# A change to a kernel

A Trainium2 kernel in raw Bass. Each change is traced through the code before it is run; then its result is given, and at the end why.

## The inputs

From the reference program:

~~~python
D_MODEL = 2048
BATCH = 1
SEQ = 256
DEPTH = 1
D_MIX = D_MODEL
D_CONF = D_MIX // 2
D_SC = D_MIX - D_CONF
CONF_KERNEL = 31
SC_KERNEL = 3
D_IN_PROJ = 2 * D_CONF + 3 * D_SC
PEER_HEADS = 8
N_KEYS = 128
N_EXPERTS = N_KEYS * N_KEYS
D_KEY = 256
D_HALF = D_KEY // 2
TOPK_HALF = 16
TOPK = 16
TOKEN_BLOCK = 128
LN_EPS = 1e-5
DEEPNORM_ALPHA = (2.0 * DEPTH) ** 0.25
DEEPNORM_BETA = (8.0 * DEPTH) ** -0.25
kernel_name = 'hybrid_conformer_shortconv_peer_layer'
_drawn_inputs = setup_inputs
def setup_inputs(seed: int = 0) -> dict:
    key = jax.random.key(seed)
    ks = jax.random.split(key, 20)
    f32 = jnp.float32
    L = DEPTH
    def nrm(k, shape, scale):
        return jax.random.normal(k, shape, f32) * scale
    return {
        'x': jax.random.normal(ks[0], (BATCH, SEQ, D_MODEL), f32),
        'w_in': nrm(ks[1], (L, D_MODEL, D_IN_PROJ), D_MODEL ** -0.5),
        'b_in': nrm(ks[2], (L, D_IN_PROJ), 0.02),
        'conf_conv_w': nrm(ks[3], (L, CONF_KERNEL, D_CONF), CONF_KERNEL ** -0.5),
        'conf_conv_b': nrm(ks[4], (L, D_CONF), 0.02),
        'conf_ln_g': 1.0 + nrm(ks[5], (L, D_CONF), 0.02),
        'conf_ln_b': nrm(ks[6], (L, D_CONF), 0.02),
        'sc_conv_w': nrm(ks[7], (L, SC_KERNEL, D_SC), SC_KERNEL ** -0.5),
        'sc_conv_b': nrm(ks[8], (L, D_SC), 0.02),
        'w_out': nrm(ks[9], (L, D_MIX, D_MODEL), D_MIX ** -0.5 * DEEPNORM_BETA),
        'b_out': nrm(ks[10], (L, D_MODEL), 0.02),
        'ln1_g': 1.0 + nrm(ks[11], (L, D_MODEL), 0.02),
        'ln1_b': nrm(ks[12], (L, D_MODEL), 0.02),
        'w_q': nrm(ks[13], (L, D_MODEL, PEER_HEADS * D_KEY), D_MODEL ** -0.5),
        'sub_keys': nrm(ks[14], (L, PEER_HEADS, 2, N_KEYS, D_HALF), D_HALF ** -0.5),
        'peer_u': nrm(ks[15], (L, N_EXPERTS, D_MODEL), D_MODEL ** -0.5),
        'peer_v': nrm(ks[16], (L, N_EXPERTS, D_MODEL), DEEPNORM_BETA),
        'ln2_g': 1.0 + nrm(ks[17], (L, D_MODEL), 0.02),
        'ln2_b': nrm(ks[18], (L, D_MODEL), 0.02),
    }
def setup_inputs(seed=0):
    import zlib
    import numpy as np
    out = dict(_drawn_inputs(seed))
    spreads = {}
    factors = {'conf_ln_g': 2.901, 'conf_ln_b': 3.508, 'sc_conv_b': 2.734, 'ln2_g': 2.826, 'ln2_b': 2.842}
    for name, (base, spread) in spreads.items():
        noise = np.random.default_rng([zlib.crc32(name.encode()), seed]).standard_normal(out[name].shape)
        drawn = base * np.exp(spread * noise) if base else spread * noise
        out[name] = __import__('jax').numpy.asarray(drawn.astype(out[name].dtype))
    for name, factor in factors.items():
        out[name] = (out[name] * factor).astype(out[name].dtype)
    return out
~~~

## The kernel

This version passes the check below. Parts that the changes do not touch are left out, as marked.

~~~python
import concourse.bass as bass
from concourse import mybir
from contextlib import ExitStack
P = 128
T = 256
TB = T // P
D = 2048
KT = D // P
HALF = KT // 2
CONF_TILES = 8
SC_TILES = 8
TAPS = 31
SC_TAPS = 3
HEADS = 8
TOPK = 16
N_KEYS = 128
DCH = 512
NCH = D // DCH
GROUP = 4
GROUPS = N_KEYS // GROUP
QUARTER = 32
GROUPS_Q = QUARTER // GROUP
BATCH = 8
PARTS = 3
ALPHA = 2.0 ** 0.25
EPS = 1e-5
RAW = 4
SPLIT = 4
LEAD = 3
HLEAD = LEAD + 1
AHEAD = 6
UP_FIRST = 8
UP_LOOPS = 8
U_CONF = 0
U_SC = U_CONF + 2 * 2 * CONF_TILES
U_OUT = U_SC + 3 * 2 * SC_TILES
U_Q = U_OUT + NCH * HALF
U_PRE = U_Q + 2 * 2 * HEADS
U_MAIN = U_PRE + AHEAD * GROUP * 2
STEP = 4
GSTEP = GROUP * STEP
U_TAIL = U_MAIN + (GROUPS - AHEAD) * GSTEP
U_END = U_TAIL + AHEAD * 2 * GROUP
X1_ORDER = [(0, 0), (0, 1), (0, 2), (1, 0), (1, 1), (0, 3), (1, 2), (1, 3)]
X1_HALF = 5
LN2_VECTOR = [(0, 0), (0, 1), (1, 0), (1, 1), (1, 2)]
LN2_POOL = [(0, 3), (0, 2), (1, 3)]
PC_B = 0
PC_CW = PC_B + 2 * CONF_TILES + 3 * SC_TILES
PC_CB = PC_CW + CONF_TILES * TAPS
PC_LG = PC_CB + CONF_TILES
PC_LB = PC_LG + CONF_TILES
PC_SW = PC_LB + CONF_TILES
PC_SB = PC_SW + SC_TILES * SC_TAPS
PC_END = PC_SB + SC_TILES
def build(nc, x_t, x_nat, w_in, w_out, w_q, u_w, v_w, params, sub_keys, b_out, ln1_g, ln1_b, ln2_g, ln2_b, out):
# ... lines 57 to 60 left out
    ALU = mybir.AluOpType
    ACT = mybir.ActivationFunctionType
    AX = mybir.AxisListType
    ds = bass.ds
    ctx = ExitStack()
    with ctx:
        def sb(name, shape, dt, where=ctx):
            return where.enter_context(nc.sbuf_tensor(name, shape, dt))
        def sem(name):
            return ctx.enter_context(nc.semaphore(name))
# ... lines 71 to 75 left out
        acc = sb("acc", [P, TB, D], f32)
        iota = sb("iota", [P, P], f32)
        iota_t = sb("iota_t", [P, P, BATCH], bf16)
        ident = sb("ident", [P, P], f32)
        stats = sb("stats", [P, TB, NCH, 6], f32)
        mv = sb("mv", [P, TB, 2], f32)
        rstd = sb("rstd", [P, TB, 1], f32)
        early = ExitStack()
        keys = sb("keys", [P, 2 * HEADS * N_KEYS], f32, early)
        xt_raw = sb("xt_raw", [P, KT, T], f32, early)
        prm = sb("prm", [P, PC_END], f32, early)
        apad = sb("apad", [P, CONF_TILES, TAPS - 1 + T], f32, early)
        cacc = sb("cacc", [P, 2, CONF_TILES, T], f32, early)
        mix_hi = sb("mix_hi", [P, KT, T], f32r, early)
# ... lines 90 to 104 left out
        tab2 = sb("tab2", [P, T], bf16)
        gate_t = sb("gate_t", [P, PARTS, T], bf16)
        gate_r = sb("gate_r", [P, T], f32)
# ... lines 108 to 127 left out
        sel = sb("sel", [P, 3, TB, HEADS, TOPK], f32, route)
# ... lines 129 to 133 left out
        bank = [ctx.enter_context(nc.psum_tensor(f"bank{i}", [P, DCH], f32)) for i in range(8)]
        y_banks = [[bank[6], bank[7]], [bank[4], bank[5]], [bank[1], bank[3]], [bank[0], bank[2]]]
        def x1_bank(b, d):
            return bank[d if b else NCH + d]
# ... lines 138 to 183 left out
        sel_done = sem("sel_done")
        sel_tr = sem("sel_tr")
        tabs_copied = sem("tabs_copied")
        tabs_done = sem("tabs_done")
# ... lines 188 to 194 left out
        cf_done = sem("cf_done")
        chi_done = sem("chi_done")
        clo_done = sem("clo_done")
        acc_done = sem("acc_done")
        ln2_in = sem("ln2_in")
        ln2_rstd = sem("ln2_rstd")
        pool_ln = sem("pool_ln")
        fin = sem("fin")
        fin_pool = sem("fin_pool")
        y0_done = sem("y0_done")
        v0_done = sem("v0_done")
        out_done = sem("out_done")
        block = ctx.enter_context(nc.Block())
        PER_HEAD = 2 * 11 + 2 + 12
        def batches(g, j):
            if isinstance(g, int) and g == 0:
                for r in range(2):
                    n = 2 * j + r
                    yield n + T // BATCH, QUARTER, QUARTER, BATCH * n, n % 2
            else:
                q = (g + 1) // GROUPS_Q + 1
                n = GROUP * ((g + 1) % GROUPS_Q) + j
                yield GROUP * (g + 1) + j + T // BATCH, QUARTER * q, QUARTER * (q % 2), BATCH * n, j % 2
        def wait_lo(engine, u, slot_u):
            slot = slot_u % SPLIT
            engine.wait_ge(lo_done[slot], u - slot + SPLIT)
        def vector_takes(u):
            if U_Q <= u < U_PRE + 2 * UP_FIRST:
                return u % SPLIT == 0 and u != U_Q
            return u % 2 == 0
        @block.sync
        def _(sp):
            def load(slot, src, u=None):
                if u is not None:
                    wait_lo(sp, u - RAW, slot)
                sp.dma_start(raw[:, slot, :], src).then_inc(raw_in[slot], 16)
            def load_x(c):
                sp.dma_start(xt_raw[:, 4 * c:4 * c + 4, :], x_t[:, 4 * c:4 * c + 4, :]).then_inc(xt_in[c], 16)
            load(0, w_in[0])
            load_x(0)
            load_x(1)
            load(1, w_in[1])
            load_x(2)
            load_x(3)
            load(2, w_in[2])
            load(3, w_in[3])
            def stream(src, base, first, end):
                with sp.Fori(first // RAW, end // RAW) as i:
                    for s in range(RAW):
                        load(s, src[RAW * i + s], base + RAW * i + s)
            stream(w_in, 0, RAW, 4 * RAW)
            sp.dma_start(acc[:, :, :], x_nat.rearrange("(b p) d -> p b d", p=P)).then_inc(xn_in, 16)
            stream(w_in, 0, 4 * RAW, 7 * RAW)
            sp.dma_start(bo[:, :], b_out.to_broadcast([P, D])).then_inc(bo_in, 16)
            stream(w_in, 0, 7 * RAW, 10 * RAW)
            sp.dma_start(keys[:, :], sub_keys).then_inc(keys_in, 16)
            stream(w_in, 0, 10 * RAW, U_OUT)
            stream(w_out, U_OUT, 0, U_Q - U_OUT)
            for dst, src in ((ln_g, ln1_g), (ln_b, ln1_b)):
                sp.dma_start(dst, src.to_broadcast([P, D])).then_inc(ln1_in, 16)
            stream(w_q, U_Q, 0, U_PRE - U_Q)
            stream(u_w, U_PRE, 0, U_MAIN - U_PRE)
            with sp.Fori(0, (U_TAIL - U_MAIN) // STEP) as i:
                for s in range(STEP):
                    load(s, v_w[2 * i + s] if s < 2 else u_w[2 * AHEAD * GROUP + 2 * i + s - 2],
                         U_MAIN + STEP * i + s)
            with sp.Fori(0, (U_END - U_TAIL) // RAW) as i:
                for s in range(RAW):
                    load(s, v_w[2 * GROUP * (GROUPS - AHEAD) + RAW * i + s], U_TAIL + RAW * i + s)
            sp.wait_ge(cf_done, 24 * GROUP)
            for dst, src in ((ln2g, ln2_g), (ln2b, ln2_b)):
                sp.dma_start(dst, src.to_broadcast([P, D])).then_inc(ln2_in, 16)
            for n, (b, d) in enumerate(LN2_VECTOR):
                sp.wait_ge(fin, n + 1)
                sp.dma_start(out[b * P:(b + 1) * P, d * DCH:(d + 1) * DCH],
                             acc[:, b, d * DCH:(d + 1) * DCH]).then_inc(out_done, 16)
            sp.wait_ge(out_done, 16 * NCH * TB)
        @block.gpsimd
        def _(pool):
            nc.gpsimd.iota(iota[:, :], [[1, P]], base=0, channel_multiplier=0,
                           allow_small_or_imprecise_dtypes=True).then_inc(iota_done, 1)
            pool.wait_ge(iota_done, 1)
            nc.gpsimd.tensor_copy(iota_t[:, :, :], iota[:, :].unsqueeze(2).to_broadcast([P, P, BATCH]))\
                .then_inc(iota_done, 1)
            nc.gpsimd.memset(ident[:, :], 0.0).then_inc(pool_done, 1)
            nc.gpsimd.memset(ones[:, :], 1.0 / (CONF_TILES * P)).then_inc(pool_done, 1)
            nc.gpsimd.memset(apad[:, :, 0:TAPS - 1], 0.0).then_inc(pool_done, 1)
            nc.gpsimd.memset(scpad[:, 0:SC_TAPS - 1], 0.0).then_inc(pool_done, 1)
            pool.wait_ge(pool_done, 4)
            nc.gpsimd.affine_select(out=ident[:, :], in_=ident[:, :], compare_op=ALU.not_equal, fill=1.0,
                                    base=0, pattern=[[-1, P]], channel_multiplier=1).then_inc(pool_done, 1)
            def stream_rest(first, end):
                assert first % RAW == 0 and end % RAW == 0
                with pool.Fori(first // RAW, end // RAW) as i:
                    for s in range(RAW):
                        if not vector_takes(end - RAW + s):
                            pool.wait_ge(hi_done, RAW * i + s + 1)
                            nc.gpsimd.tensor_tensor(w_lo[s][:, :], raw[:, s, :], w_hi[s][:, :].bitcast(f32),
                                                    ALU.subtract).then_inc(lo_done[s], SPLIT)
            stream_rest(0, U_Q)
            pool.wait_ge(hi_done, U_Q + 1)
            nc.gpsimd.tensor_tensor(w_lo[0][:, :], raw[:, 0, :], w_hi[0][:, :].bitcast(f32),
                                    ALU.subtract).then_inc(lo_done[0], SPLIT)
            stream_rest(U_Q, U_PRE + 2 * UP_FIRST)
            stream_rest(U_PRE + 2 * UP_FIRST, U_END)
            pool.wait_ge(ln2_in, 32)
            for n, (b, d) in enumerate(LN2_POOL):
                pool.wait_ge(ln2_rstd, b + 1)
                sl = slice(d * DCH, (d + 1) * DCH)
                nc.gpsimd.tensor_scalar(acc[:, b, sl], acc[:, b, sl], mv[:, b, 0:1], rstd[:, b, :],
                                        ALU.subtract, ALU.mult).then_inc(pool_ln, 1)
                pool.wait_ge(pool_ln, 2 * n + 1)
                nc.gpsimd.tensor_tensor(acc[:, b, sl], acc[:, b, sl], ln2g[:, sl], ALU.mult).then_inc(pool_ln, 1)
                pool.wait_ge(pool_ln, 2 * n + 2)
                nc.gpsimd.tensor_tensor(acc[:, b, sl], acc[:, b, sl], ln2b[:, sl], ALU.add).then_inc(fin_pool, 1)
        @block.scalar
        def _(act):
            act.dma_start(prm[:, :], params).then_inc(prm_in, 16)
            def hi(u, slot_u):
                act.wait_ge(raw_in[slot_u % RAW], 16 // RAW * (u - slot_u % RAW) + 16)
                if not isinstance(u, int) or u >= SPLIT:
                    act.wait_ge(used, USED0 + u - (SPLIT - 1))
                nc.scalar.activation(w_hi[slot_u % SPLIT][:, :], raw[:, slot_u % RAW, :], ACT.Copy).then_inc(hi_done, 1)
            def x_hi(c):
                act.wait_ge(xt_in[c], 16)
                nc.scalar.activation(xt_hi[:, 4 * c:4 * c + 4, :], xt_raw[:, 4 * c:4 * c + 4, :],
                                     ACT.Copy).then_inc(xhi_done, 1)
            hi(0, 0)
            x_hi(0)
# ... lines 324 to 330 left out
            with act.Fori(0, CONF_TILES // 2) as i:
                for b in range(2):
# ... lines 333 to 338 left out
                    nc.scalar.activation(sig[:, b, :], bank[2 + b][:, 0:T], ACT.Sigmoid,
                                         bias=prm[:, ds(PC_B + 2 * t + 1, 1)]).then_inc(sig_done, 1)
                    hi(u + HLEAD + 3, U_CONF + 4 * b + HLEAD + 3)
            for s in range(2):
                hi(U_SC + HLEAD + s, U_SC + HLEAD + s)
            with act.Fori(0, SC_TILES // 4) as i:
                for b in range(4):
# ... lines 346 to 351 left out
                    nc.scalar.activation(hval[:, b % 2, :], bank[2 + b % 2][:, 0:T], ACT.Identity,
                                         bias=prm[:, ds(PC_B + 2 * CONF_TILES + 3 * t + 1, 1)]).then_inc(h_done, 1)
                    for s in range(5, 8):
                        hi(u + HLEAD + s, U_SC + 6 * b + HLEAD + s)
                    act.wait_ge(sc_step, 5 * t + 5)
                    nc.scalar.activation(mix_hi[:, ds(CONF_TILES + t, 1), :].rearrange("p a t -> p (a t)"), smix[:, :],
                                         ACT.Copy).then_inc(s_hi_done, 1)
            def stream_hi(first, n):
                for u in range(first, first + n):
                    hi(u, u)
# ... lines 362 to 370 left out
            for h in range(2):
                for t in range(4 * h, 4 * h + 4):
                    nc.scalar.activation(cacc[:, 1, t, :], cacc[:, 0, t, :], ACT.Silu,
                                         bias=prm[:, PC_LB + t:PC_LB + t + 1],
                                         scale=prm[:, PC_LG + t:PC_LG + t + 1]).then_inc(silu_done, 1)
                act.wait_ge(silu_done, 4 * h + 4)
                nc.scalar.activation(mix_hi[:, 4 * h:4 * h + 4, :], cacc[:, 1, 4 * h:4 * h + 4, :],
                                     ACT.Copy).then_inc(a_hi_done, 1)
                stream_hi(o + 13 + h, 1)
            stream_hi(o + 15, 13)
            act.wait_ge(ln_var, 1)
            nc.scalar.activation(rstd[:, 0, :], mv[:, 0, 1:2], ACT.Sqrt).then_inc(ln_std, 1)
            stream_hi(o + 28, 4)
            act.wait_ge(ln_var, 2)
            nc.scalar.activation(rstd[:, 1, :], mv[:, 1, 1:2], ACT.Sqrt).then_inc(ln_std, 1)
            for n, (b, d) in enumerate(X1_ORDER):
                act.wait_ge(x1_tr, n + 1)
# ... lines 388 to 390 left out
            with act.Fori(0, HEADS // 2) as i:
                for b in range(4):
# ... lines 393 to 396 left out
                    act.wait_ge(s_ready, SC0 + t)
                    nc.scalar.activation(q_t[b % 2][:, :], bank[b % 2][:, 0:T], ACT.Copy).then_inc(qt_done, 1)
                    hi(u + HLEAD + 1, U_Q + 2 * b + HLEAD + 1)
            def gelu(c, bank_no, u_next, again=True):
                act.wait_ge(used, USED0 + u_next)
                if again:
                    act.wait_ge(clo_done, c - AHEAD * GROUP + 1)
                nc.scalar.activation(stash[:, ds(c % (AHEAD * GROUP), 1), :].rearrange("p a t -> p (a t)"),
                                     bank[bank_no][:, 0:T], ACT.Gelu).then_inc(gelu_done, 1)
            def gates_out(m, slot, t0, b):
                act.wait_ge(g_done, m + 1)
                nc.scalar.activation(gates[:, ds(slot, QUARTER), ds(t0, BATCH)].rearrange("p e t -> p t e"),
                                     bank[2 + b][:, :].rearrange("p (t w e) -> p t w e", w=2, e=QUARTER)[:, :, 0, :],
                                     ACT.Copy).then_inc(gates_up, 1)
            def coef_hi(c, r, j):
                act.wait_ge(cf_done, c + 1)
                nc.scalar.activation(c_hi[r][:, j, :],
                                     stash[:, ds(c % (AHEAD * GROUP), 1), :].rearrange("p a t -> p (a t)"),
                                     ACT.Copy).then_inc(chi_done, 1)
            for c in range(UP_FIRST):
                stream_hi(U_PRE + 2 * c + HLEAD, 2)
                if c == 3:
                    act.wait_ge(rt_exp_in, 1)
                    nc.scalar.activation(sel[:, 2], sel[:, 2], ACT.Exp).then_inc(rt_exp, 1)
                gelu(c, c % 2, U_PRE + 2 * c + 2, False)
            act.wait_ge(sel_tr, 1)
            nc.scalar.activation(gate_t[:, 0, :], bank[5][:, 0:T], ACT.Copy).then_inc(tabs_copied, 1)
            with act.Fori(0, UP_LOOPS) as i:
                u = U_PRE + 2 * UP_FIRST + 4 * i + HLEAD
                ur = U_PRE + 2 * UP_FIRST + HLEAD
                for n in range(4):
                    m = 4 * i + n
                    gates_out(m, 0, BATCH * m, n % 2)
                    hi(u + n, ur + n)
                    if n % 2:
                        gelu(UP_FIRST + 2 * i + n // 2, n // 2, u - HLEAD + n + 1, False)
            for c in range(GROUP):
                coef_hi(c, 0, c)
            def group(g, par, ups, builds):
                for j in range(GROUP):
                    if ups:
                        u, ur = U_MAIN + GSTEP * g + STEP * j, U_MAIN + STEP * j
                    else:
                        u, ur = U_TAIL + 2 * GROUP * (g - GROUPS + AHEAD) + 2 * j, U_TAIL + 2 * j
                    if not (isinstance(g, int) and g == GROUPS - 1):
                        coef_hi(GROUP * (g + 1) + j, (par + 1) % 2, j)
                    n = STEP if ups else 2
                    for s in range(n):
                        if s == n - 1 and builds:
                            for m, _, slot, t0, r in batches(g, j):
                                gates_out(m, slot, t0, r)
                        if not (isinstance(u, int) and u + HLEAD + s >= U_END):
                            hi(u + HLEAD + s, ur + HLEAD + s)
                    if ups:
                        gelu(GROUP * (g + AHEAD) + j, j % 2, u + STEP)
# ... lines 452 to 456 left out
                group(g, g % 2, True, False)
            with act.Fori((GROUPS - AHEAD) // 2, GROUPS // 2 - 1) as p:
                for b in range(2):
                    group(2 * p + b, b, False, False)
            for g in range(GROUPS - 2, GROUPS):
                group(g, g % 2, False, False)
            for b in range(TB):
                act.wait_ge(ln_var, TB + b + 1)
                nc.scalar.activation(rstd[:, b, :], mv[:, b, 1:2], ACT.Sqrt).then_inc(ln_std, 1)
            for n, (b, d) in enumerate(LN2_POOL):
                act.wait_ge(fin_pool, n + 1)
                act.dma_start(out[b * P:(b + 1) * P, d * DCH:(d + 1) * DCH],
                              acc[:, b, d * DCH:(d + 1) * DCH]).then_inc(out_done, 16)
        @block.vector
        def _(dve):
            tt = nc.vector.tensor_tensor
            ts = nc.vector.tensor_scalar
            stt = nc.vector.scalar_tensor_tensor
            def lo(u, slot_u):
                if vector_takes(slot_u):
                    dve.wait_ge(hi_done, u + 1)
                    tt(w_lo[slot_u % SPLIT][:, :], raw[:, slot_u % RAW, :], w_hi[slot_u % SPLIT][:, :].bitcast(f32),
                       ALU.subtract).then_inc(lo_done[slot_u % SPLIT], SPLIT)
            def stream_lo(first, n):
                for u in range(first, first + n):
                    lo(u, u)
# ... lines 483 to 485 left out
            def x_lo(c):
                dve.wait_ge(xhi_done, c + 1)
                tt(xt_lo[:, 4 * c:4 * c + 4, :], xt_raw[:, 4 * c:4 * c + 4, :],
                   xt_hi[:, 4 * c:4 * c + 4, :].bitcast(f32), ALU.subtract).then_inc(xlo_done, 1)
            lo(0, 0)
            for c in range(4):
# ... lines 492 to 495 left out
            def tap(t, k, first_wait):
                a = apad[:, ds(t, 1), k:k + T]
                w = prm[:, ds(PC_CW + TAPS * t + k, 1)]
                s = cacc[:, k % 2, ds(t, 1), :]
                dve.wait_ge(taps_done, TAPS0 + first_wait)
                if k == 0:
                    i = ts(s, a, w, prm[:, ds(PC_CB + t, 1)], ALU.mult, ALU.add)
                elif k == 1:
                    i = ts(s, a, w, None, ALU.mult)
                else:
                    i = stt(s, a, w, s, ALU.mult, ALU.add)
                i.then_inc(taps_done, 1)
            chain = [0]
            def link(ins):
                chain[0] += 1
                ins.then_inc(ln_chain, 1)
                return chain[0]
            def chunk(b, d):
                return acc[:, b, d * DCH:(d + 1) * DCH]
            def add_chunk(b, d, psum):
                return link(tt(chunk(b, d), psum[:, :], chunk(b, d), ALU.add))
            def chunk_stats(b, d, added):
                dve.wait_ge(ln_chain, added)
                return link(nc.vector.bn_stats(stats[:, b, d, :], chunk(b, d)))
            def moments(b):
                dve.wait_ge(ln_chain, chain[0])
                dve.wait_ge(ln_chain, link(nc.vector.bn_aggr(mv[:, b, :],
                                                             stats[:, b, :, :].rearrange("p c s -> p (c s)"))))
                nc.vector.tensor_scalar_add(mv[:, b, 1:2], mv[:, b, 1:2], EPS).then_inc(ln_var, 1)
            def inverse(b, count):
                dve.wait_ge(ln_std, count)
                return link(nc.vector.reciprocal(rstd[:, b, :], rstd[:, b, :]))
            def centre(b, d, g):
                return link(stt(chunk(b, d), chunk(b, d), mv[:, b, 0:1], g[:, d * DCH:(d + 1) * DCH],
                                ALU.subtract, ALU.mult))
            def scale(b, d, b_, needs, done):
                dve.wait_ge(ln_chain, needs)
                stt(chunk(b, d), chunk(b, d), rstd[:, b, :], b_[:, d * DCH:(d + 1) * DCH],
                    ALU.mult, ALU.add).then_inc(done, 1)
            def x1_lo(n):
                b, d = X1_ORDER[n]
                dve.wait_ge(x1hi_done, n + 1)
                tt(xt_lo[:, 4 * d:4 * d + 4, b * P:(b + 1) * P], x1_bank(b, d)[:, :].rearrange("p (k t) -> p k t", t=P),
                   xt_hi[:, 4 * d:4 * d + 4, b * P:(b + 1) * P].bitcast(f32), ALU.subtract).then_inc(x1lo_done, 1)
# ... lines 540 to 560 left out
            LO_AT = (1, 4, 7, 10, 13, H2 - 1)
            MIX_AT = 9
# ... lines 563 to 660 left out
            NEG = -3.0e38
# ... lines 662 to 715 left out
            R = [PER_HEAD * (HEADS + 1)]
            def link_rt(ins):
                R[0] += 1
                ins.then_inc(rt, 1)
            lo_units = [u for u in range(U_PRE + 5, U_PRE + 2 * UP_FIRST + LEAD) if vector_takes(u)]
            def lo_next_unit():
                u = lo_units.pop(0)
                lo(u, u)
            dve.wait_ge(rt, R[0])
            tt(sel[:, 2], tv[:, :, :, :], tv[:, :, :, 0:1].to_broadcast([P, TB, HEADS, TOPK]),
               ALU.subtract).then_inc(rt_exp_in, 1)
            link_rt(nc.vector.tensor_single_scalar(tab_u[:, 0], tci[:, :, :, :], 4, ALU.logical_shift_right))
            link_rt(nc.vector.tensor_single_scalar(tab_u[:, 1], tci[:, :, :, :], 15, ALU.bitwise_and))
# ... lines 729 to 733 left out
            def matches(n):
                half, b = decodes[n]
                link_rt(tt(eq[n % 2][:, :, :, :], tab_f[:, half, b].unsqueeze(2).to_broadcast([P, HEADS, TOPK, TOPK]),
                        iota16[:, :, :].unsqueeze(1).to_broadcast([P, HEADS, TOPK, TOPK]), ALU.is_equal))
# ... lines 738 to 762 left out
            tt(sel[:, 2], sel[:, 2], ssum[:, :, :].unsqueeze(3).to_broadcast([P, TB, HEADS, TOPK]),
               ALU.mult).then_inc(sel_done, 1)
            while lo_units:
                lo_next_unit()
            dve.wait_ge(sel_tr, 1)
            nc.vector.tensor_copy(tab1[:, :], bank[4][:, 0:T]).then_inc(tabs_done, 1)
            nc.vector.tensor_copy(tab2[:, :], bank[4][:, T:2 * T]).then_inc(tabs_done, 1)
            dve.wait_ge(tabs_copied, 1)
            tt(gate_r[:, :], bank[5][:, 0:T], gate_t[:, 0, :], ALU.subtract).then_inc(tabs_done, 1)
            dve.wait_ge(tabs_done, 3)
            nc.vector.tensor_copy(gate_t[:, 1, :], gate_r[:, :]).then_inc(tabs_done, 1)
            dve.wait_ge(tabs_done, 4)
            tt(gate_t[:, 2, :], gate_r[:, :], gate_t[:, 1, :], ALU.subtract).then_inc(tabs_done, 1)
            dve.wait_ge(tabs_done, 5)
            def onehot2(m, key0, t0):
                if not (isinstance(m, int) and m == 0):
                    dve.wait_ge(oh_chain, m)
                tt(oh2[:, :, :], iota_t[:, ds(key0, QUARTER), :],
                   tab2[:, ds(t0, BATCH)].unsqueeze(1).to_broadcast([P, QUARTER, BATCH]), ALU.is_equal)\
                    .then_inc(oh_first, 1)
            def onehot1(m, t0, b):
                if not (isinstance(m, int) and m < 2):
                    dve.wait_ge(g_done, m - 1)
                tt(oh1[b][:, :, :], iota_t[:, :, :],
                   tab1[:, ds(t0, BATCH)].unsqueeze(1).to_broadcast([P, P, BATCH]), ALU.is_equal).then_inc(oh_done, 1)
            def gated(m, t0, b):
                dve.wait_ge(oh_first, m + 1)
                tt(oh2g[b][:, :, :, :], oh2[:, :, :].unsqueeze(1).to_broadcast([P, PARTS, QUARTER, BATCH]),
                   gate_t[:, :, ds(t0, BATCH)].unsqueeze(2).to_broadcast([P, PARTS, QUARTER, BATCH]),
                   ALU.mult).then_inc(oh_chain, 1)
            def build(m, key0, t0, b):
                onehot2(m, key0, t0)
                onehot1(m, t0, b)
                gated(m, t0, b)
            def gates_add(m, slot, t0, b):
                dve.wait_ge(gates_up, m + 1)
                sl = gates[:, ds(slot, QUARTER), ds(t0, BATCH)].rearrange("p e t -> p t e")
                tt(sl, bank[2 + b][:, :].rearrange("p (t w e) -> p t w e", w=2, e=QUARTER)[:, :, 1, :], sl,
                   ALU.add).then_inc(gates_done, 1)
            build(0, 0, 0, 0)
            build(1, 0, BATCH, 1)
            def up_pair(i):
                u = U_PRE + 2 * UP_FIRST + 4 * i + LEAD
                ur = U_PRE + 2 * UP_FIRST + LEAD
                for n in range(4):
                    m = 4 * i + n
                    gates_add(m, 0, BATCH * m, n % 2)
                    if not isinstance(m, int) or m + 2 < T // BATCH:
                        build(m + 2, 0, BATCH * (m + 2), n % 2)
                    lo(u + n, ur + n)
            with dve.Fori(0, UP_LOOPS - 1) as i:
                up_pair(i)
            up_pair(UP_LOOPS - 1)
            def stashed(c):
                return stash[:, ds(c % (AHEAD * GROUP), 1), :].rearrange("p a t -> p (a t)")
            def coef(c, slot, gates_needed):
                dve.wait_ge(gelu_done, c + 1)
                dve.wait_ge(gates_done, GATES0 + gates_needed)
                tt(stashed(c), stashed(c), gates[:, ds(slot, 1), :].rearrange("p a t -> p (a t)"),
                   ALU.mult).then_inc(cf_done, 1)
            def coef_lo(c, r, j):
                dve.wait_ge(chi_done, c + 1)
                tt(c_lo[r][:, j, :], stashed(c), c_hi[r][:, j, :].bitcast(f32), ALU.subtract).then_inc(clo_done, 1)
            dve.wait_ge(xres_done, 3)
            for c in range(GROUP):
                coef(c, c, T // BATCH)
            for c in range(GROUP):
                coef_lo(c, 0, c)
            for n in range(2):
                build(T // BATCH + n, QUARTER, BATCH * n, n)
            def add_v(u_next, c, b2):
                dve.wait_ge(used, USED0 + u_next)
                for b in range(TB):
                    sl = acc[:, b, c * DCH:(c + 1) * DCH]
                    i = tt(sl, bank[4 + 2 * (b2 % 2) + b][:, :], sl, ALU.add)
                i.then_inc(acc_done, 1)
            def group(g, par, ups, builds):
                g_last = isinstance(g, int) and g == GROUPS - 1
                more = not g_last
                for j in range(GROUP):
                    if ups:
                        u, ur = U_MAIN + GSTEP * g + STEP * j, U_MAIN + STEP * j
                    else:
                        u, ur = U_TAIL + 2 * GROUP * (g - GROUPS + AHEAD) + 2 * j, U_TAIL + 2 * j
                    c = GROUP * (g + 1) + j
                    turn = list(batches(g, j)) if builds else []
                    if isinstance(g, int) and g == 0:
                        coef(c, GROUP + j, T // BATCH)
                        lo(u + LEAD, ur + LEAD)
                        coef_lo(c, 1, j)
                        for s in range(1, 3):
                            lo(u + LEAD + s, ur + LEAD + s)
                        add_v(u + 2, j, j)
                        for m, key0, slot, t0, r in turn:
                            gates_add(m, slot, t0, r)
                            if m + 2 < 2 * GROUP + T // BATCH:
                                build(m + 2, key0, t0 + 2 * BATCH, r)
                        lo(u + LEAD + 3, ur + LEAD + 3)
                        continue
                    m, key0, slot, t0, r = turn[0] if builds else (None,) * 5
                    def split(s):
                        if not (isinstance(u, int) and u + LEAD + s >= U_END):
                            lo(u + LEAD + s, ur + LEAD + s)
                    if more:
                        coef(c, GROUP * ((g + 1) % (2 * GROUPS_Q)) + j, (T // BATCH) * ((g + 1) // GROUPS_Q + 1))
                    if builds:
                        onehot2(m, key0, t0)
                    split(0)
                    if more:
                        coef_lo(c, (par + 1) % 2, j)
                    if builds:
                        onehot1(m, t0, j % 2)
                    split(1)
                    if builds:
                        gated(m, t0, j % 2)
                    if ups:
                        split(2)
                    if g_last and j == GROUP - 1:
                        dve.wait_ge(v0_done, 1)
                        chunk_stats(0, j, add_chunk(0, j, bank[4 + 2 * (j % 2)]))
                        continue
                    add_v(u + 2, j, j)
                    if g_last:
                        dve.wait_ge(acc_done, GROUP * g + j + 1)
                        for b in range(TB):
                            chunk_stats(b, j, chain[0])
                    if ups:
                        split(3)
                    if builds:
                        gates_add(m, slot, t0, j % 2)
# ... lines 893 to 926 left out
        def _(pe):
            mm = nc.tensor.matmul
            def stationary_unit(u, slot_u, half, dst, x_ready=None):
                wait_lo(pe, u, slot_u)
                hi_w, lo_w = w_hi[slot_u % SPLIT], w_lo[slot_u % SPLIT]
                for k in range(HALF):
                    kk = HALF * half + k
                    if x_ready and k % 4 == 0:
                        pe.wait_ge(x_ready, kk // 4 + 1)
                    sl = slice(k * P, (k + 1) * P)
                    st, en = half == 0 and k == 0, half == 1 and k == HALF - 1
                    mm(dst, hi_w[:, sl], xt_hi[:, kk, :], start=st, stop=False)
                    mm(dst, hi_w[:, sl], xt_lo[:, kk, :], start=False, stop=False)
                    i = mm(dst, lo_w[:, sl], xt_hi[:, kk, :], start=False, stop=en)
                i.then_inc(used, 1)
# ... lines 942 to 949 left out
            with pe.Fori(0, SC_TILES // 4) as i:
                for b in range(4):
# ... lines 952 to 955 left out
                    for w in range(3):
                        for h in range(2):
                            n = 6 * b + 2 * w + h
                            stationary_unit(U_SC + 24 * i + n, U_SC + n, h, bank[2 * w + b % 2][:, 0:T])
            def out_units(u0, k0, d, first, last):
                whole = not (last and d == NCH - 1)
                for n, blocks in [(n, [0, 1]) for n in range(4)] if whole else [(n, [b]) for b in (0, 1) for n in range(4)]:
                    wait_lo(pe, u0 + n, u0 + n)
                    hi_w, lo_w = w_hi[(u0 + n) % SPLIT], w_lo[(u0 + n) % SPLIT]
                    for k in range(2):
                        kk = k0 + 2 * n + k
                        if u0 < U_OUT + 4:
                            pe.wait_ge(s_done, S0 + kk - CONF_TILES + 1)
                        if u0 == U_OUT + 4 * NCH and k == 0:
                            pe.wait_ge(a_lo_done, n // 2 + 1)
                        st, en = first and n == 0 and k == 0, last and n == 3 and k == 1
                        w1, w2 = hi_w[:, k * DCH:(k + 1) * DCH], lo_w[:, k * DCH:(k + 1) * DCH]
                        for b in blocks:
                            a1, a2 = mix_hi[:, kk, b * P:(b + 1) * P], mix_lo[:, kk, b * P:(b + 1) * P]
                            dst = y_banks[d][b][:, :]
                            mm(dst, a1, w1, start=st, stop=False)
                            mm(dst, a1, w2, start=False, stop=False)
                            i = mm(dst, a2, w1, start=False, stop=en)
                    if 1 in blocks:
                        i.then_inc(used, 1)
                    elif n == 3:
                        i.then_inc(y0_done, 1)
# ... lines 983 to 992 left out
            i.then_inc(var_done, 1)
            pe.wait_ge(veps_done, 1)
            out_units(U_OUT + 12, CONF_TILES, 3, True, False)
            for d in range(NCH):
                out_units(U_OUT + 16 + 4 * d, 0, d, False, True)
            pe.wait_ge(pool_done, 5)
            for n, (b, d) in enumerate(X1_ORDER):
                pe.wait_ge(x1_done, n + 1)
                for k in range(4):
                    i = nc.tensor.transpose(x1_bank(b, d)[:, k * P:(k + 1) * P],
                                            acc[:, b, d * DCH + k * P:d * DCH + (k + 1) * P], ident[:, :])
                i.then_inc(x1_tr, 1)
            pe.wait_ge(keys_in, 16)
            def scores(t, b4, h_pair):
                pe.wait_ge(qt_done, t + 1)
                pe.wait_ge(rt, PER_HEAD * (2 * h_pair + b4 // 2) + 11 * (b4 % 2) + 6)
                for b in range(TB):
                    i = mm(bank[2 + b4 % 2][:, b * P:(b + 1) * P], q_t[b4 % 2][:, b * P:(b + 1) * P],
                           keys[:, ds(N_KEYS * t, N_KEYS)], start=True, stop=True)
                i.then_inc(s_ready, 1)
            def q_tiles(i, last):
                for b4 in range(4):
                    n = 2 * b4
                    stationary_unit(U_Q + 8 * i + n + 1, U_Q + n + 1, 1, bank[b4 % 2][:, 0:T])
                    if not (last and b4 == 3):
                        stationary_unit(U_Q + 8 * i + n + 2, U_Q + n + 2, 0, bank[(b4 + 1) % 2][:, 0:T])
                    scores(4 * i + b4, b4, i)
            pe.wait_ge(x1lo_done, X1_HALF)
            stationary_unit(U_Q, U_Q, 0, bank[0][:, 0:T])
            pe.wait_ge(x1lo_done, 8)
            with pe.Fori(0, HEADS // 2 - 1) as i:
                q_tiles(i, False)
            q_tiles(HEADS // 2 - 1, True)
            def up(c, c_ring, u, ur, between=None):
                if not (isinstance(c, int) and c < 2):
                    pe.wait_ge(gelu_done, c - 1)
                for h in range(2):
                    stationary_unit(u + h, ur + h, h, bank[c_ring % 2][:, 0:T])
                    if h == 0 and between:
                        between()
            for c in range(UP_FIRST):
                up(c, c, U_PRE + 2 * c, U_PRE + 2 * c)
            pe.wait_ge(sel_done, 1)
            for w in range(3):
                dst = bank[4 + w // 2]
                for b in range(TB):
                    i = nc.tensor.transpose(dst[:, (w % 2) * T + b * P:(w % 2) * T + (b + 1) * P],
                                            sel[:, w, b].rearrange("p h k -> p (h k)"), ident[:, :])
            i.then_inc(sel_tr, 1)
            def gate_batch(m, b):
                pe.wait_ge(oh_done, m + 1)
                pe.wait_ge(oh_chain, m + 1)
                if not (isinstance(m, int) and m < 2):
                    pe.wait_ge(gates_done, GATES0 + m - 1)
                for t in range(BATCH):
                    mm(bank[2 + b][:, 2 * t * QUARTER:2 * (t + 1) * QUARTER], oh1[b][:, :, t],
                       oh2g[b][:, 0:2, :, t].rearrange("p w e -> p (w e)"), start=True, stop=False)
                    i = mm(bank[2 + b][:, 2 * t * QUARTER:(2 * t + 1) * QUARTER], oh1[b][:, :, t],
                           oh2g[b][:, 2, :, t], start=False, stop=True)
                i.then_inc(g_done, 1)
            with pe.Fori(0, UP_LOOPS) as i:
                for b in range(2):
                    gate_batch(4 * i + 2 * b, 0)
                    up(UP_FIRST + 2 * i + b, b, U_PRE + 2 * UP_FIRST + 4 * i + 2 * b, U_PRE + 2 * UP_FIRST + 2 * b,
                       lambda: gate_batch(4 * i + 2 * b + 1, 1))
            def down(n, par, j, u, ur, free):
                if free:
                    pe.wait_ge(acc_done, n - 1)
                last = isinstance(n, int) and n == GROUPS * GROUP - 1
                for h, blocks in ((0, [0]), (1, [0]), (0, [1]), (1, [1])) if last else ((0, [0, 1]), (1, [0, 1])):
                    wait_lo(pe, u + h, ur + h)
                    if j == 0:
                        pe.wait_ge(clo_done, n + 2 * h + 2)
# ... lines 1066 to 1079 left out
            def group(g, par, ups, builds):
                first = isinstance(g, int) and g == 0
                for j in range(GROUP):
                    if ups:
                        u, ur = U_MAIN + GSTEP * g + STEP * j, U_MAIN + STEP * j
                    else:
                        u, ur = U_TAIL + 2 * GROUP * (g - GROUPS + AHEAD) + 2 * j, U_TAIL + 2 * j
                    down(GROUP * g + j, par % 2, j, u, ur, not (first and j < 2))
                    turn = list(batches(g, j)) if builds else []
                    if len(turn) == 2:
                        gate_batch(turn[0][0], turn[0][4])
                    if ups:
                        up(GROUP * (g + AHEAD) + j, j, u + 2, ur + 2,
                           (lambda: gate_batch(turn[-1][0], turn[-1][4])) if builds else None)
# ... lines 1094 to 1104 left out
_OUT_SHAPE = (1, T, D)
def kernel(**inputs):
# ... lines 1107 to 1113 left out
    def stationary_units(w):
        n = w.shape[1] // P
        return w.reshape(2, HALF, P, n, P).transpose(3, 0, 2, 1, 4)
# ... lines 1117 to 1142 left out
    for name, value in laid.items():
        value = _np.ascontiguousarray(value)
        arrays[f"in_{name}_dram"] = value
        args.append(nc.dram_tensor(f"in_{name}_dram", value.shape, _mybir.dt.from_np(value.dtype),
                                   kind="ExternalInput").ap())
    args.append(nc.dram_tensor("out_dram", _OUT_SHAPE[1:], _mybir.dt.float32, kind="ExternalOutput").ap())
# ... lines 1149 to 1152 left out
~~~

## The check

Each version is built for the chip and then run in the instruction-level simulator with its race detector on. The run must end, and the outputs must be finite and agree with the reference within bounds. A version can fail by a data race, a semaphore race, a deadlock, NaN or inf, wrong values, a read of memory that it has not written, or a refusal by the build. The simulator fills memory that was never written with NaN and refuses most reads of bytes that still belong to an earlier tile.

## Change 1, to the kernel above

~~~diff
--- before.py
+++ after.py
@@ -80,6 +80,7 @@
         stats = sb("stats", [P, TB, NCH, 6], f32)
         mv = sb("mv", [P, TB, 2], f32)
         rstd = sb("rstd", [P, TB, 1], f32)
+        neg_mean = sb("neg_mean", [P, TB, 1], f32)
         early = ExitStack()
         keys = sb("keys", [P, 2 * HEADS * N_KEYS], f32, early)
         xt_raw = sb("xt_raw", [P, KT, T], f32, early)
@@ -198,6 +199,8 @@
         acc_done = sem("acc_done")
         ln2_in = sem("ln2_in")
         ln2_rstd = sem("ln2_rstd")
+        neg_done = sem("neg_done")
+        normed = sem("normed")
         pool_ln = sem("pool_ln")
         fin = sem("fin")
         fin_pool = sem("fin_pool")
@@ -299,13 +302,10 @@
             stream_rest(U_PRE + 2 * UP_FIRST, U_END)
             pool.wait_ge(ln2_in, 32)
             for n, (b, d) in enumerate(LN2_POOL):
-                pool.wait_ge(ln2_rstd, b + 1)
                 sl = slice(d * DCH, (d + 1) * DCH)
-                nc.gpsimd.tensor_scalar(acc[:, b, sl], acc[:, b, sl], mv[:, b, 0:1], rstd[:, b, :],
-                                        ALU.subtract, ALU.mult).then_inc(pool_ln, 1)
-                pool.wait_ge(pool_ln, 2 * n + 1)
+                pool.wait_ge(normed, 2 * n + 2)
                 nc.gpsimd.tensor_tensor(acc[:, b, sl], acc[:, b, sl], ln2g[:, sl], ALU.mult).then_inc(pool_ln, 1)
-                pool.wait_ge(pool_ln, 2 * n + 2)
+                pool.wait_ge(pool_ln, n + 1)
                 nc.gpsimd.tensor_tensor(acc[:, b, sl], acc[:, b, sl], ln2b[:, sl], ALU.add).then_inc(fin_pool, 1)
         @block.scalar
         def _(act):
@@ -414,24 +414,31 @@
                                      stash[:, ds(c % (AHEAD * GROUP), 1), :].rearrange("p a t -> p (a t)"),
                                      ACT.Copy).then_inc(chi_done, 1)
             for c in range(UP_FIRST):
-                stream_hi(U_PRE + 2 * c + HLEAD, 2)
+                stream_hi(U_PRE + 2 * c + HLEAD, 1)
+                if c == UP_FIRST - 1:
+                    act.wait_ge(sel_tr, 1)
+                    nc.scalar.activation(gate_t[:, 0, :], bank[6][:, 0:T], ACT.Copy).then_inc(tabs_copied, 1)
+                    nc.scalar.activation(tab2[:, :], bank[5][:, 0:T], ACT.Copy).then_inc(tabs_copied, 1)
+                stream_hi(U_PRE + 2 * c + HLEAD + 1, 1)
                 if c == 3:
                     act.wait_ge(rt_exp_in, 1)
                     nc.scalar.activation(sel[:, 2], sel[:, 2], ACT.Exp).then_inc(rt_exp, 1)
                 gelu(c, c % 2, U_PRE + 2 * c + 2, False)
-            act.wait_ge(sel_tr, 1)
-            nc.scalar.activation(gate_t[:, 0, :], bank[5][:, 0:T], ACT.Copy).then_inc(tabs_copied, 1)
-            with act.Fori(0, UP_LOOPS) as i:
+            def up_pair(i, last):
                 u = U_PRE + 2 * UP_FIRST + 4 * i + HLEAD
                 ur = U_PRE + 2 * UP_FIRST + HLEAD
                 for n in range(4):
                     m = 4 * i + n
                     gates_out(m, 0, BATCH * m, n % 2)
+                    if last and n == 3:
+                        for c in range(GROUP):
+                            coef_hi(c, 0, c)
                     hi(u + n, ur + n)
                     if n % 2:
                         gelu(UP_FIRST + 2 * i + n // 2, n // 2, u - HLEAD + n + 1, False)
-            for c in range(GROUP):
-                coef_hi(c, 0, c)
+            with act.Fori(0, UP_LOOPS - 1) as i:
+                up_pair(i, False)
+            up_pair(UP_LOOPS - 1, True)
             def group(g, par, ups, builds):
                 for j in range(GROUP):
                     if ups:
@@ -460,9 +467,22 @@
                     group(2 * p + b, b, False, False)
             for g in range(GROUPS - 2, GROUPS):
                 group(g, g % 2, False, False)
+            n_normed = 0
             for b in range(TB):
                 act.wait_ge(ln_var, TB + b + 1)
                 nc.scalar.activation(rstd[:, b, :], mv[:, b, 1:2], ACT.Sqrt).then_inc(ln_std, 1)
+                nc.scalar.activation(neg_mean[:, b, :], mv[:, b, 0:1], ACT.Copy, scale=-1.0).then_inc(neg_done, 1)
+                act.wait_ge(neg_done, b + 1)
+                mine = [d for block, d in LN2_POOL if block == b]
+                for d in mine:
+                    nc.scalar.activation(acc[:, b, d * DCH:(d + 1) * DCH], acc[:, b, d * DCH:(d + 1) * DCH],
+                                         ACT.Identity, bias=neg_mean[:, b, :]).then_inc(normed, 1)
+                    n_normed += 1
+                    act.wait_ge(ln2_rstd, b + 1)
+                    act.wait_ge(normed, n_normed)
+                    nc.scalar.activation(acc[:, b, d * DCH:(d + 1) * DCH], acc[:, b, d * DCH:(d + 1) * DCH],
+                                         ACT.Copy, scale=rstd[:, b, :]).then_inc(normed, 1)
+                    n_normed += 1
             for n, (b, d) in enumerate(LN2_POOL):
                 act.wait_ge(fin_pool, n + 1)
                 act.dma_start(out[b * P:(b + 1) * P, d * DCH:(d + 1) * DCH],
@@ -766,14 +786,14 @@
                 lo_next_unit()
             dve.wait_ge(sel_tr, 1)
             nc.vector.tensor_copy(tab1[:, :], bank[4][:, 0:T]).then_inc(tabs_done, 1)
-            nc.vector.tensor_copy(tab2[:, :], bank[4][:, T:2 * T]).then_inc(tabs_done, 1)
             dve.wait_ge(tabs_copied, 1)
-            tt(gate_r[:, :], bank[5][:, 0:T], gate_t[:, 0, :], ALU.subtract).then_inc(tabs_done, 1)
+            tt(gate_r[:, :], bank[6][:, 0:T], gate_t[:, 0, :], ALU.subtract).then_inc(tabs_done, 1)
+            dve.wait_ge(tabs_done, 2)
+            nc.vector.tensor_copy(gate_t[:, 1, :], gate_r[:, :]).then_inc(tabs_done, 1)
             dve.wait_ge(tabs_done, 3)
-            nc.vector.tensor_copy(gate_t[:, 1, :], gate_r[:, :]).then_inc(tabs_done, 1)
+            tt(gate_t[:, 2, :], gate_r[:, :], gate_t[:, 1, :], ALU.subtract).then_inc(tabs_done, 1)
             dve.wait_ge(tabs_done, 4)
-            tt(gate_t[:, 2, :], gate_r[:, :], gate_t[:, 1, :], ALU.subtract).then_inc(tabs_done, 1)
-            dve.wait_ge(tabs_done, 5)
+            dve.wait_ge(tabs_copied, 2)
             def onehot2(m, key0, t0):
                 if not (isinstance(m, int) and m == 0):
                     dve.wait_ge(oh_chain, m)
@@ -806,10 +826,13 @@
                 ur = U_PRE + 2 * UP_FIRST + LEAD
                 for n in range(4):
                     m = 4 * i + n
+                    if m_last := isinstance(m, int) and m == T // BATCH - 1:
+                        lo(u + n, ur + n)
                     gates_add(m, 0, BATCH * m, n % 2)
                     if not isinstance(m, int) or m + 2 < T // BATCH:
                         build(m + 2, 0, BATCH * (m + 2), n % 2)
-                    lo(u + n, ur + n)
+                    if not m_last:
+                        lo(u + n, ur + n)
             with dve.Fori(0, UP_LOOPS - 1) as i:
                 up_pair(i)
             up_pair(UP_LOOPS - 1)
@@ -824,10 +847,11 @@
                 dve.wait_ge(chi_done, c + 1)
                 tt(c_lo[r][:, j, :], stashed(c), c_hi[r][:, j, :].bitcast(f32), ALU.subtract).then_inc(clo_done, 1)
             dve.wait_ge(xres_done, 3)
-            for c in range(GROUP):
-                coef(c, c, T // BATCH)
-            for c in range(GROUP):
-                coef_lo(c, 0, c)
+            for c in range(0, GROUP, 2):
+                for n in range(c, c + 2):
+                    coef(n, n, T // BATCH)
+                for n in range(c, c + 2):
+                    coef_lo(n, 0, n)
             for n in range(2):
                 build(T // BATCH + n, QUARTER, BATCH * n, n)
             def add_v(u_next, c, b2):
@@ -996,12 +1020,15 @@
             for d in range(NCH):
                 out_units(U_OUT + 16 + 4 * d, 0, d, False, True)
             pe.wait_ge(pool_done, 5)
-            for n, (b, d) in enumerate(X1_ORDER):
+            def transpose_x1(n):
+                b, d = X1_ORDER[n]
                 pe.wait_ge(x1_done, n + 1)
                 for k in range(4):
                     i = nc.tensor.transpose(x1_bank(b, d)[:, k * P:(k + 1) * P],
                                             acc[:, b, d * DCH + k * P:d * DCH + (k + 1) * P], ident[:, :])
                 i.then_inc(x1_tr, 1)
+            for n in range(X1_HALF):
+                transpose_x1(n)
             pe.wait_ge(keys_in, 16)
             def scores(t, b4, h_pair):
                 pe.wait_ge(qt_done, t + 1)
@@ -1019,6 +1046,8 @@
                     scores(4 * i + b4, b4, i)
             pe.wait_ge(x1lo_done, X1_HALF)
             stationary_unit(U_Q, U_Q, 0, bank[0][:, 0:T])
+            for n in range(X1_HALF, TB * NCH):
+                transpose_x1(n)
             pe.wait_ge(x1lo_done, 8)
             with pe.Fori(0, HEADS // 2 - 1) as i:
                 q_tiles(i, False)
@@ -1030,15 +1059,15 @@
                     stationary_unit(u + h, ur + h, h, bank[c_ring % 2][:, 0:T])
                     if h == 0 and between:
                         between()
+            def transpose_selections():
+                pe.wait_ge(sel_done, 1)
+                for w in range(3):
+                    for b in range(TB):
+                        i = nc.tensor.transpose(bank[4 + w][:, b * P:(b + 1) * P],
+                                                sel[:, w, b].rearrange("p h k -> p (h k)"), ident[:, :])
+                i.then_inc(sel_tr, 1)
             for c in range(UP_FIRST):
-                up(c, c, U_PRE + 2 * c, U_PRE + 2 * c)
-            pe.wait_ge(sel_done, 1)
-            for w in range(3):
-                dst = bank[4 + w // 2]
-                for b in range(TB):
-                    i = nc.tensor.transpose(dst[:, (w % 2) * T + b * P:(w % 2) * T + (b + 1) * P],
-                                            sel[:, w, b].rearrange("p h k -> p (h k)"), ident[:, :])
-            i.then_inc(sel_tr, 1)
+                up(c, c, U_PRE + 2 * c, U_PRE + 2 * c, transpose_selections if c == UP_FIRST - 1 else None)
             def gate_batch(m, b):
                 pe.wait_ge(oh_done, m + 1)
                 pe.wait_ge(oh_chain, m + 1)
~~~

### Trace

1. The hunks in order.
- New SBUF tensor `neg_mean` [P, TB, 1] f32; new semaphores `neg_done`, `normed`.
- GpSimd LN2 loop: `tensor_scalar` and the `ln2_rstd` wait removed; waits `normed >= 2n+2`, `pool_ln >= n+1`.
- ScalarE `UP_FIRST` loop: `stream_hi` split; at c=7 waits `sel_tr`, copies bank[6] to `gate_t[:,0]`, bank[5] to `tab2` (`tabs_copied`).
- ScalarE `up_pair`: last trip peeled; `coef_hi(0..3)` moved before `hi(u+3)`.
- ScalarE tail: `neg_mean`, then Identity and Copy on `acc` chunks of `LN2_POOL`.
- VectorE tables: `tab2` copy removed, `gate_r` from bank[6], `tabs_done` renumbered, wait `tabs_copied >= 2`.
- VectorE `up_pair`: at m=31 `lo` precedes `gates_add`.
- VectorE `coef`/`coef_lo` in pairs.
- TensorE: x1 transposes 5..7 moved after unit `U_Q` half 0.
- TensorE: selection transposes into banks 4, 5, 6, between the halves of `up(7)`.

2. Moved x1 transposes. `x1_bank` gives n=0..4 banks 4, 5, 6, 0, 1 and n=5..7 banks 7, 2, 3. Unit `U_Q` writes bank[0] after `pe.wait_ge(x1lo_done, X1_HALF)`, so the n=3 readers of bank[0] have finished. It reads `xt` kk 0..7, chunks d=0,1 of both blocks, all within n=0..4. Banks 7, 2, 3 are apart from the open group in bank[0]. `pe.wait_ge(x1lo_done, 8)` still guards half 1.

3. Does the later `x1_tr` close a cycle? Unit `U_Q` needs `lo_done[0]` from GpSimd after `hi_done >= U_Q+1`. U_OUT=80, U_Q=112, HLEAD=4. `stream_hi(o + 28, 4)` stands before the x1 loop. With o at U_OUT+HLEAD=84 it covers 112..115, but o is set in lines left out. `x1lo_done >= 5` needs `x1_lo(4)`; the VectorE order of `scale` and `x1_lo` is left out as well, as is the body of the ScalarE x1 loop (388 to 390). The printed lines show no cycle here.

4. Selection transposes inside `up(7)`. U_PRE=144. `up(7)` runs unit 158 into bank[1], then `transpose_selections`, then unit 159. The transposes write banks 4, 5, 6, not bank[1], so the accumulation bits of bank[1] stay. Is bank[6] free? Its last printed readers are x1 n=2 (`x1_lo`, covered by `x1lo_done >= 8`). `sel_done` comes before `while lo_units`; the list `lo_units` is 152, 156, 160, 162 in all. Unit 158 (158%4=2, below 160) belongs to GpSimd and needs hi(158), issued at c=5 (units 158, 159). TensorE reaches the transposes.

5. ScalarE at c=7. It runs hi(162), which waits `used` for unit 158 done (u-3=159 units), satisfied before the transposes. Then `act.wait_ge(sel_tr, 1)`. `sel_done` needs `rt_exp`, given at c=3. Could earlier `lo_next_unit` calls block `sel_done`? The highest unit is 162, whose hi precedes the `sel_tr` wait. hi(163) waits for unit 159, which follows the transposes. No cycle.

6. PSUM readers after `sel_tr`. VectorE reads bank[4], ScalarE reads bank[6] then bank[5]. VectorE reads bank[6] after `dve.wait_ge(tabs_copied, 1)`, the completion of the ScalarE bank[6] read. Both increments come from ScalarE, whose queue the Trainium skill, page "PSUM — Partial Sum Buffer", gives as strict FIFO, so value 1 names the first copy. `tabs_done`: tab1 1, gate_r 2, gate_t[1] 3, gate_t[2] 4; waits 2, 3, 4 match. `dve.wait_ge(tabs_copied, 2)` orders `tab2` before `onehot2`. The bf16 write holds indices below 128, exact. The next TensorE write to banks 4..6 is in `down`, behind `clo_done`, which follows the VectorE table code.

7. `coef_hi` moved into the last `up_pair` (i=7). u=160+28+4=192=U_MAIN on ScalarE. Order: gates_out(28), hi(192), gates_out(29), hi(193), gelu(22), gates_out(30), hi(194), gates_out(31), coef_hi(0..3), hi(195), gelu(23). `coef_hi(c)` waits `cf_done >= c+1`. VectorE u=191: at n=3, lo(194) (194 even, taken) waits `hi_done >= 195`, given by hi(194) before the coef_hi block. `gates_add(31)` waits `gates_up >= 32`, given. `coef(0..3)` needs `gelu_done` 1..4 and 32 gate adds, given. Pairs: coef0, coef1, coef_lo0 (chi_done 1), coef_lo1, coef2, coef3; ScalarE coef_hi0, 1 need cf 1, 2 only. The chain resolves.

8. hi(194) waits for 191 units done, unit 190. TensorE i=7, b=1: gate_batch(30), unit 190, gate_batch(31), unit 191. gate_batch(30) needs build(30), issued at m=28 after gates_add(28). gate_batch(31) needs build(31) at m=29 and `gates_done` at GATES0 + 30. gates_add(30) needs gates_out(30), before hi(194). All precede. hi(195) waits for unit 191, whose slot 3 was split earlier. `xres_done` is raised in lines left out; the same wait stood before `coef` already, and ScalarE has only hi(195) and gelu(23) newly behind it. `c_hi[0]` is written one hi and one gelu earlier; what shares its bytes is in lines left out.

9. LN2 on ScalarE. b=0: wait `ln_var >= 3`, Sqrt, Copy with scale -1.0 into `neg_mean[:,0]`, wait `neg_done >= 1`. `mv[:,b,0:1]` was written by `bn_aggr`, waited in `moments` before the `ln_var` increment. The Trainium skill, page "ScalarE: Activation LUTs", allows an immediate or per-partition scale; the Copy has no bias pointer, and the bias pointer rides on Identity. `mine` is [3, 2] for b=0, [3] for b=1, the order of `LN2_POOL`. `normed`: 1, 2 for (0,3), 3, 4 for (0,2), 5, 6 for (1,3); GpSimd waits 2, 4, 6. `act.wait_ge(normed, n_normed)` closes the same-engine read after write. `pool_ln` gains one per n, wait n+1 matches.

10. Is `acc` final before the Identity? `ln_var` follows `moments(b)`, which waits for all `chunk_stats` via `ln_chain`, and these follow the last adds. The ScalarE chunks (0,3), (0,2), (1,3) are disjoint from `LN2_VECTOR`. `rstd` is read after `act.wait_ge(ln2_rstd, b + 1)`, the wait GpSimd dropped.

11. Does the new `ln2_rstd >= 1` wait, ahead of Sqrt b=1, deadlock? It would if VectorE raised `ln2_rstd` for block 0 only after `ln_std` of block 1. Those lines (893 to 926) are left out. `v0_done` and the block-0-first last `down` show block 0 finishing ahead of block 1; no printed line makes the cycle. The value (x - mean) * rstd is unchanged up to rounding.

12. No printed line yields a fault. The open points are deadlocks resting on unseen order (steps 3 and 11). The riskiest new access is the ScalarE scale of `acc` by `rstd[:, b, :]`, closed by `act.wait_ge(ln2_rstd, b + 1)` and `act.wait_ge(normed, n_normed)`. The forecast is a pass.

Verdict before the run: it passes the check (chance of passing: 66 in 100).

### Result

The version passed the check.

## Why change 1 passed

A near version failed with a data race:

~~~text
PsumBankConflict: PSUM bank conflict (core 0): Activation READ(bank4) and the earlier DVE READ(bank4) both use PSUM bank 4, partitions 0-31, and nothing orders them: the earlier instruction is DVE instruction #758 and engine Activation is only synchronized with DVE instructions through #756.
Prior Instruction I-5085 : DVE TensorCopy wait:S[sel_tr]>=1 out=[dt.bfloat16@tab1_set:[[256, 128], [1, 256]]] in=[dt.float32@bank4_set:[[512, 128], [1, 256]]]  update:S[tabs_done]++1
Current Instruction I-1176 : ACT Activation out=[dt.bfloat16@tab2_set:[[256, 128], [1, 256]]] in=[dt.float32@bank4_set+256:[[512, 128], [1, 256]], 0, 1, 0] func=ActivationFunctionType.Copy  update:S[tabs_copied]++1
~~~

From that version to this one:

~~~diff
--- before.py
+++ after.py
@@ -418,6 +418,6 @@
                 if c == UP_FIRST - 1:
                     act.wait_ge(sel_tr, 1)
-                    nc.scalar.activation(gate_t[:, 0, :], bank[5][:, 0:T], ACT.Copy).then_inc(tabs_copied, 1)
-                    nc.scalar.activation(tab2[:, :], bank[4][:, T:2 * T], ACT.Copy).then_inc(tabs_copied, 1)
+                    nc.scalar.activation(gate_t[:, 0, :], bank[6][:, 0:T], ACT.Copy).then_inc(tabs_copied, 1)
+                    nc.scalar.activation(tab2[:, :], bank[5][:, 0:T], ACT.Copy).then_inc(tabs_copied, 1)
                 stream_hi(U_PRE + 2 * c + HLEAD + 1, 1)
                 if c == 3:
@@ -788,5 +788,5 @@
             nc.vector.tensor_copy(tab1[:, :], bank[4][:, 0:T]).then_inc(tabs_done, 1)
             dve.wait_ge(tabs_copied, 1)
-            tt(gate_r[:, :], bank[5][:, 0:T], gate_t[:, 0, :], ALU.subtract).then_inc(tabs_done, 1)
+            tt(gate_r[:, :], bank[6][:, 0:T], gate_t[:, 0, :], ALU.subtract).then_inc(tabs_done, 1)
             dve.wait_ge(tabs_done, 2)
             nc.vector.tensor_copy(gate_t[:, 1, :], gate_r[:, :]).then_inc(tabs_done, 1)
@@ -1063,7 +1063,6 @@
                 pe.wait_ge(sel_done, 1)
                 for w in range(3):
-                    dst = bank[4 + w // 2]
                     for b in range(TB):
-                        i = nc.tensor.transpose(dst[:, (w % 2) * T + b * P:(w % 2) * T + (b + 1) * P],
+                        i = nc.tensor.transpose(bank[4 + w][:, b * P:(b + 1) * P],
                                                 sel[:, w, b].rearrange("p h k -> p (h k)"), ident[:, :])
                 i.then_inc(sel_tr, 1)
~~~

The most fragile place is the move of the `tab2` copy from VectorE to ScalarE. Both engines start on `wait_ge(sel_tr, 1)`, and nothing orders the VectorE `tab1` copy against the ScalarE copies.

The rule comes from the Trainium skill, page "PSUM — Partial Sum Buffer": two engines on one bank and quadrant at once collide, even read against read at disjoint columns. The message agrees.

In the near version, `dst = bank[4 + w // 2]` packed w=0 and w=1 into bank 4. I-5085 (VectorE, `tab1`) read columns 0 to 255 and I-1176 (ScalarE, `tab2`) read `bank[4][:, T:2 * T]`, with no wait between them. In the kernel before the change, both bank 4 reads were VectorE copies, so only one engine read that bank.

The line that keeps this version right is `nc.tensor.transpose(bank[4 + w][:, b * P:(b + 1) * P], ...)`. Each table has its own bank: VectorE reads 4, ScalarE reads 6 and then 5. Both engines read bank 6, and `dve.wait_ge(tabs_copied, 1)` holds the `gate_r` subtract behind the ScalarE copy. The pass is a simulator result; the chip was not run.

The trace in hindsight. The forecast was right. Step 6 decided it: it assigned banks 4, 5 and 6 to their readers and closed bank 6 with `tabs_copied`. Step 12 ranked the `rstd` scale riskiest, but the near run points to the banks. Step 6 took completion order from queue order. Steps 3, 8 and 11 rested on left-out lines, as did step 4 on bank 6 being free and step 6 on `down` and the index range. The run ended, so the deadlock doubts of steps 3 and 11 are settled for the simulator.

To carry over. When a PSUM read moves from VectorE to ScalarE, list every other reader of that bank released by the same semaphore. Disjoint columns do not protect two engines reading the same partitions; separate banks or a wait between the reads do.
